# A change to a kernel

A Trainium2 kernel in Tile. Each change is traced through the code before it is run; then its result is given, and at the end why.

## The inputs

From the reference program:

~~~python
D_MODEL = 1024
BATCH = 1
SEQ = 256
DEPTH = 2
GRID_W = 64
CTX_LEN = 256
N_HEADS = 16
HEAD_DIM = D_MODEL // N_HEADS
NA_ROWS = 8
NA_COLS = 16
CONV_WIDTH = 3
FFN_HIDDEN = -(-8 * D_MODEL // (3 * 256)) * 256
EPS = 1e-6
NEG_INF = -1e30
N_MIXERS = 2
N_A = (DEPTH + 1) // 2
N_B = DEPTH // 2
A_HEADS = 4
A_DQK = D_MODEL // 8
A_DV = D_MODEL // 4
A_CHUNK = 64
A_TOK = 2 * A_HEADS * A_DQK + 2 * A_HEADS * A_DV + 2 * A_HEADS
B_HEADS = 16
B_KV_HEADS = 2
B_GROUP = B_HEADS // B_KV_HEADS
B_HD = D_MODEL // 16
B_WINDOW = 128
B_BLOCK = 128
B_TOK = (B_HEADS + 2 * B_KV_HEADS) * B_HD
ROT_DIM = B_HD // 4
ROPE_THETA = 500000.0
N_MEM = 256
M_HEADS = 4
M_HD = D_MODEL // 8
M_Q = M_HEADS * M_HD
A_IN = A_TOK + M_Q
B_IN = B_TOK + M_Q
A_OUT = A_HEADS * A_DV + M_Q
B_OUT = B_HEADS * B_HD + M_Q
D_FF = 256 * ((8 * D_MODEL // 3 + 255) // 256)
_drawn_inputs = setup_inputs
def setup_inputs(seed=0):
    out = dict(first_inputs(seed))
    for name, value in second_inputs(seed + 1).items():
        if name != "x":
            out[name + "_2"] = value
    return out
def setup_inputs(seed=0):
    import zlib
    import numpy as np
    out = dict(_drawn_inputs(seed))
    spreads = {}
    factors = {'attn_q_norm': 8.0,
     'attn_k_norm': 8.0,
     'attn_rpb': 8.0,
     'mem_norm_g_2': 8.0,
     'ffn1_norm_g_2': 4.127,
     'ffn2_norm_g_2': 4.383,
     'xa_q_norm_g_2': 8.0,
     'xa_k_norm_g_2': 8.0,
     'a_h_norm_g_2': 5.836,
     'b_q_norm_g_2': 24.637,
     'b_k_norm_g_2': 27.769,
     'b_sinks_2': 64.0}
    for name, (base, spread) in spreads.items():
        noise = np.random.default_rng([zlib.crc32(name.encode()), seed]).standard_normal(out[name].shape)
        drawn = base * np.exp(spread * noise) if base else spread * noise
        out[name] = __import__('jax').numpy.asarray(drawn.astype(out[name].dtype))
    for name, factor in factors.items():
        out[name] = (out[name] * factor).astype(out[name].dtype)
    return out
~~~

## The kernel

This version passes the check below. Parts that the changes do not touch are left out, as marked.

~~~python
from contextlib import ExitStack
from itertools import chain
import concourse.bass as bass
import concourse.tile as tile
from concourse import mybir
F32 = mybir.dt.float32
F32R = mybir.dt.float32r
I32 = mybir.dt.int32
AF = mybir.ActivationFunctionType
ALU = mybir.AluOpType
AX = mybir.AxisListType
PSUM = bass.MemoryType.PSUM
P = 128
D = 1024
KB = D // P
T = 256
# ... lines 17 to 19 left out
NEG = -1e30
# ... lines 21 to 51 left out
class WeightStream:
    UNIT = 1024
    def __init__(self, net, es, specs, raw_bufs, split_bufs, ahead):
# ... lines 55 to 58 left out
        self.raw_pool = es.enter_context(net.tc.tile_pool(name="wraw", bufs=raw_bufs))
        self.split_pool = es.enter_context(net.tc.tile_pool(name="wsplit", bufs=split_bufs))
# ... lines 61 to 63 left out
        self.raw = []
        self.ready = []
        self.width = 512
    def load(self, upto):
        while self.loaded < min(upto, len(self.specs)):
            ap, nk, ncol, _ = self.specs[self.loaded]
            raw = self.raw_pool.tile([P, self.UNIT], F32, name="wraw", tag="raw")
            self.nc.sync.dma_start(raw[:, : nk * ncol].rearrange("p (k c) -> p k c", k=nk), ap)
            self.raw.append((raw, nk, ncol))
            self.loaded += 1
    def _split(self):
        self.load(self.split + self.raw_bufs)
        raw, nk, ncol = self.raw.pop(0)
        n = nk * ncol
        v = lambda t: t[:, :n].rearrange("p (k c) -> p k c", k=nk)
        if self.specs[self.split][3]:
            self.ready.append((v(raw), None, nk, ncol))
        else:
            hi = self.split_pool.tile([P, self.UNIT], F32R, name="whi", tag="hi")
            lo = self.split_pool.tile([P, self.UNIT], F32R, name="wlo", tag="lo")
            for c0 in range(0, n, self.width):
                cs = slice(c0, min(n, c0 + self.width))
                self.nc.scalar.copy(hi[:, cs], raw[:, cs])
                self.nc.vector.tensor_tensor(lo[:, cs], raw[:, cs], hi[:, cs].bitcast(F32), ALU.subtract)
            self.ready.append((v(hi), v(lo), nk, ncol))
        self.split += 1
    def take(self):
        while self.split < len(self.specs) and self.split <= self.used + self.ahead:
            self._split()
        self.used += 1
        return self.ready.pop(0)
def wspec(w, k0, nk, c0, ncol, raw=False):
    return (w[k0 * P : (k0 + nk) * P, c0 : c0 + ncol].rearrange("(k p) c -> p k c", p=P), nk, ncol, raw)
def cols_units(w, c0, ncol, kblocks, raw=False):
    step = WeightStream.UNIT // ncol
    out = []
    i = 0
    while i < len(kblocks):
        n = 1
        while n < step and i + n < len(kblocks) and kblocks[i + n] == kblocks[i] + n:
            n += 1
        out.append(wspec(w, kblocks[i], n, c0, ncol, raw))
        i += n
    return out
# ... lines 108 to 110 left out
def ada_units(w, j, raw):
    return cols_units(w, j * 512, 512, list(range(8)), raw)
def mix_units(w, parts):
    s = []
    for ks in parts:
        ncol = max(256, WeightStream.UNIT // len(ks))
        for c0 in range(0, D, ncol):
            s += cols_units(w, c0, ncol, ks)
    return s
def ffn_units(w_in, w_out, parts):
    s = []
    for b0, b1 in parts:
        for g in range(b0 // 2, b1 // 2):
            s += cols_units(w_in, g * 256, 256, list(range(8)))
            s += cols_units(w_in, HID + g * 256, 256, list(range(8)))
        for j in range(4):
            s += cols_units(w_out, j * 256, 256, list(range(b0, b1)))
    return s
class Net:
    def __init__(self, tc, a, out, es):
# ... lines 131 to 136 left out
        self.cp = es.enter_context(tc.tile_pool(name="const", bufs=1))
        self.tp = es.enter_context(tc.tile_pool(name="tmp", bufs=8))
        self.rp = es.enter_context(tc.tile_pool(name="rows", bufs=2))
        self.sp = es.enter_context(tc.tile_pool(name="small", bufs=2))
# ... lines 141 to 146 left out
        self.ident = self.k("ident")
# ... lines 148 to 150 left out
        nc.vector.memset(self.mean, 1.0 / D)
        self.X = self.cp.tile([P, KB, T], F32, name="X")
        self.mod = self.cp.tile([P, 2, 48, 2], F32, name="mod")
        self.modA = self.cp.tile([P, 4, KB, 2], F32, name="modA")
    def banks(self, nmain, naux):
        self.psum.close()
        pool = self.tc.tile_pool
        self.pm = self.psum.enter_context(pool(name="pm", bufs=nmain, space=PSUM, reuse_waits="tile"))
        self.pa = self.psum.enter_context(pool(name="pa", bufs=naux, space=PSUM, reuse_waits="tile"))
    def half_banks(self, first):
        self.psum.close()
        self.halves = [self.psum.enter_context(ExitStack()) for _ in range(2)]
# ... lines 163 to 166 left out
    def open_half(self, i, name):
        self.halves[i].close()
        bufs = 1 if name == "pg" else 4
        self.pg[i] = self.halves[i].enter_context(
            self.tc.tile_pool(name=f"{name}{i}", bufs=bufs, space=PSUM, side=("left", "right")[i], reuse_waits="tile"))
    def p(self, name):
        lo, hi = PCOLS[name]
        return self.pk[:, lo:hi]
    def k(self, name):
        lo, hi = CCOLS[name]
# ... lines 177 to 179 left out
    def small(self, n, tag):
        return self.sp.tile([P, n], F32, name=tag, tag=tag)
    def main_bank(self):
        return self.pm.tile([P, 512], F32, name="pm", tag="pm")
    def aux_bank(self):
        return self.pa.tile([P, 512], F32, name="pa", tag="pa")
# ... lines 186 to 191 left out
        mm(ps, ah, bh, start=first, stop=False)
        mm(ps, ah, bl, start=False, stop=False)
        mm(ps, al, bh, start=False, stop=last)
    def split(self, hi, lo, src, scale=None):
        nc = self.nc
        if scale is None:
            nc.scalar.copy(hi, src)
            nc.vector.tensor_tensor(lo, src, hi.bitcast(F32), ALU.subtract)
        else:
            nc.scalar.activation(hi, src, AF.Copy, scale=scale)
            nc.vector.scalar_tensor_tensor(lo, src, scale, hi.bitcast(F32), ALU.mult, ALU.subtract)
    def newton(self, y, a, tag):
# ... lines 204 to 207 left out
        else:
            g, t = self.small(n, tag + "_g"), self.small(n, tag + "_t")
# ... lines 210 to 214 left out
    def wstat(self, pss, xh, xl, kblocks):
        done = 0
        while done < len(kblocks):
            unit = self.ws.take()
            self.wstat_unit(unit, pss, xh, xl, kblocks, done)
            done += unit[2]
    def wstat_unit(self, unit, pss, xh, xl, kblocks, done):
        hi, lo, nk, ncol = unit
        for c in range(ncol // P):
            cs = slice(c * P, (c + 1) * P)
            for kk in range(nk):
                kb = kblocks[done + kk]
                self.mm3(pss[c], hi[:, kk, cs], lo[:, kk, cs], xh[:, kb, :], xl[:, kb, :],
                         done + kk == 0, done + kk == len(kblocks) - 1)
    def xstat_steps(self, bank, tiles, xh, xl, units):
        for i, t in enumerate(tiles):
            ts = slice(t * P, (t + 1) * P)
            ps = bank[:, i * T : (i + 1) * T]
            for kb in range(KB):
                hi, lo, _, _ = units[kb // 4]
                self.mm3(ps, xh[:, kb, ts], xl[:, kb, ts], hi[:, kb % 4, :], lo[:, kb % 4, :], kb == 0, kb == KB - 1)
            yield 2.6
    def pair_unit(self, unit, pss, x2, done, nblocks):
        hi, lo, nk, ncol = unit
        for c in range(ncol // P):
            cs = slice(c * P, (c + 1) * P)
            for kk in range(nk):
                self.nc.tensor.matmul(pss[c], hi[:, kk, cs], x2[:, done + kk], start=done + kk == 0, stop=False)
            for kk in range(nk):
                self.nc.tensor.matmul(pss[c][:, 0, :], lo[:, kk, cs], x2[:, done + kk, 0, :], start=False, stop=done + kk == nblocks - 1)
    def take2(self):
        return [self.ws.take(), self.ws.take()]
    def xstat(self, bank, xh, xl):
        for _ in self.xstat_steps(bank, range(2), xh, xl, self.take2()):
            pass
    def partial(self, kblocks, yh, yl, evac, bank=None):
        j = 0
        while j < KB // 2:
            units = [self.ws.take()]
            ncol = units[0][3]
            while sum(u[2] for u in units) < len(kblocks):
                units.append(self.ws.take())
            banks = [(bank or self.main_bank)() for _ in range(ncol // T)]
            for c in range(ncol // P):
                done = 0
                for hi, lo, nk, _ in units:
                    for kk in range(nk):
                        kb = kblocks[done + kk]
                        cs = slice(c * P, (c + 1) * P)
                        self.mm3(banks[c // 2][:, (c % 2) * T : (c % 2 + 1) * T], hi[:, kk, cs], lo[:, kk, cs], yh[:, kb, :], yl[:, kb, :],
                                 done + kk == 0, done + kk == len(kblocks) - 1)
                    done += nk
# ... lines 267 to 270 left out
    def squares(self, src, acc):
        nc = self.nc
        sq = self.tmp()
        n = src.shape[-1] if len(src.shape) == 2 else src.shape[1] * src.shape[2]
        v = sq[:, :n]
        nc.scalar.activation(v if len(src.shape) == 2 else v.rearrange("p (a t) -> p a t", a=src.shape[1]), src, AF.Square)
        new = self.rp.tile([P, 512], F32, name="acc", tag="acc")
        if acc is None:
            nc.vector.tensor_copy(new[:, :n], v)
        else:
            nc.vector.tensor_tensor(new[:, :n], acc[:, :n], v, ALU.add)
        return new
    def rstd_cols(self, accs, ntile, tag):
        nc = self.nc
        ps = self.aux_bank()
        for t in range(ntile):
            for i, acc in enumerate(accs):
                nc.tensor.matmul(ps[:, t : t + 1], acc[:, t * P : (t + 1) * P], self.mean[:, 0:1],
                                 start=i == 0, stop=i == len(accs) - 1)
        m = self.small(4, "rc_m")
        nc.vector.tensor_scalar(m[:, :ntile], ps[:, :ntile], EPS, None, ALU.add)
        r = self.small(4, tag)
        self.newton(r[:, :ntile], m[:, :ntile], "rc")
        return r
    def rows_from_cols(self, r, ntile):
        nc = self.nc
        dg = self.tmp()
        for t in range(ntile):
            nc.vector.tensor_scalar(dg[:, t * P : (t + 1) * P], self.ident, r[:, t : t + 1], None, ALU.mult)
        ps = self.aux_bank()
        nc.tensor.matmul(ps[:, : ntile * P], self.ones, dg[:, : ntile * P], start=True, stop=True)
        return ps
    def rstd_rows(self, acc, ps):
# ... lines 304 to 308 left out
        R = self.rp.tile([P, T], F32, name="R", tag="R", bufs=1)
        self.newton(R, m, "rr")
        return R
    def gained(self, j, gain, x2, acc):
        for kb in (2 * j, 2 * j + 1):
            self.split(x2[:, kb, 0, :], x2[:, kb, 1, :], self.X[:, kb, :], gain[:, kb : kb + 1])
        return self.squares(self.X[:, 2 * j : 2 * j + 2, :], acc)
    def ada_start(self):
        nc = self.nc
        sil = self.sil = self.cp.tile([P, 16], F32, name="sil")
        self.ada_plan = AdaPlan()
        self.ada_pending = []
        nc.scalar.activation(sil, self.pk[:, 0:16], AF.Silu)
        self.c4 = self.cp.tile([P, KB, 4], F32R, name="c4")
        for v in range(2):
            s = sil[:, 8 * v : 8 * v + 8]
            self.split(self.c4[:, :, 2 * v], self.c4[:, :, 2 * v + 1], s)
    def ada_fast(self, layer, j):
        nc = self.nc
        ps = self.aux_bank()
        done = 0
        while done < KB:
            hi, lo, nk, _ = self.ws.take()
            for kk in range(nk):
                kb = done + kk
                nc.tensor.matmul(ps[0:4, :], self.c4[:, kb, :], hi[:, kk, :], start=kb == 0, stop=False)
                nc.tensor.matmul(ps[0:4, :], self.c4[:, kb, :], lo[:, kk, :], start=False, stop=kb == KB - 1)
            done += nk
            if done < KB:
                yield
        row = self.tmp()
        nc.scalar.copy(row[0:4, :], ps[0:4, :])
        yield
        pt = self.aux_bank()
        for b in range(4):
            nc.tensor.transpose(pt[:, 4 * b : 4 * b + 4], row[0:4, b * P : (b + 1) * P], self.ident[0:4, 0:4])
        m = self.mod[:, layer, 4 * j : 4 * j + 4, :]
        bias = self.p(f"b_ada{layer}")[:, 4 * j : 4 * j + 4, None].to_broadcast([P, 4, 2])
        col = self.small(16, "ada_col")
        nc.vector.tensor_copy(col, pt[:, :16])
# ... lines 349 to 362 stand in the diff
        ps = self.aux_bank()
        sil = self.sil.rearrange("p (v k) -> p k v", v=2)
        done = 0
        while done < KB:
            w, _, nk, _ = self.ws.take()
            for kk in range(nk):
                nc.tensor.matmul(ps[0:2, :], sil[:, done + kk, :], w[:, kk, :], start=done + kk == 0, stop=done + kk == KB - 1)
            done += nk
            if done < KB:
                yield
        row = self.tmp()
        nc.scalar.copy(row[0:2, :], ps[0:2, :])
        yield
# ... lines 376 to 415 stand in the diff
                pass
        self.ada_pending = []
    def mod_scale(self, layer, which, half):
        nv = 2 - layer * which
        hs = slice(4 * half, 4 * half + 4)
        g = self.p(("norm_mix" if which == 0 else "norm_ffn") + str(layer))[:, hs, None].to_broadcast([P, 4, nv])
        sc = self.mod[:, layer, (3 * which + 1) * 8 + 4 * half : (3 * which + 1) * 8 + 4 * half + 4, 0:nv]
        self.nc.vector.scalar_tensor_tensor(self.modA[:, 2 * layer + which, hs, 0:nv], sc, 1.0, g, ALU.add, ALU.mult)
    def mvec(self, layer, piece, kb, v):
        return self.mod[:, layer, piece * 8 + kb, v : v + 1]
    def row_stats(self, accs, keep=None):
        r = self.rstd_cols(accs, 2, "rcol")
        R = self.rows_from_cols(r, 2)[:, :T]
        if keep is not None:
            self.nc.scalar.copy(keep, R)
            return keep
        return R
    def modulate(self, layer, which, v, src, R, blocks, xh, xl):
        nc = self.nc
        a = self.modA[:, 2 * layer + which, :, :]
        i = 0
        while i < len(blocks):
            n = 1 if i < 2 else 2
            kb = blocks[i]
            t = self.tmp()[:, : n * T].rearrange("p (k t) -> p k t", k=n)
            nc.vector.tensor_tensor(t, src[:, kb : kb + n, :], R[:, None, :].to_broadcast([P, n, T]), ALU.mult)
            for c in range(n):
                nc.scalar.activation(t[:, c, :], t[:, c, :], AF.Identity, bias=self.mvec(layer, 3 * which, kb + c, v),
                                     scale=a[:, kb + c, v : v + 1])
            self.split(xh[:, kb : kb + n, :], xl[:, kb : kb + n, :], t)
# ... lines 446 to 452 stand in the diff
        if not accs:
# ... lines 454 to 460 stand in the diff
        nc = self.nc
        first = True
        k8 = list(range(8))
        for part, (b0, b1) in enumerate(parts):
            for g in range(b0 // 2, b1 // 2):
                gate = [self.main_bank() for _ in range(2)]
                up = [self.main_bank() for _ in range(2)]
                if first:
                    units = [self.ws.take() for _ in range(4)]
                    for v in range(2):
                        vs = slice(v * T, (v + 1) * T)
                        for i, dst in enumerate((gate, up)):
                            for h in range(2):
                                self.wstat_unit(units[2 * i + h], [d[:, vs] for d in dst], xh[:, :, vs], xl[:, :, vs], k8, 4 * h)
                else:
                    self.wstat(gate, xh, xl, k8)
                    between("hid", g, 0)
                    self.wstat(up, xh, xl, k8)
                for c in range(2):
                    blk = 2 * g + c - b0
                    sg = self.tmp()
                    nc.scalar.activation(sg, gate[c], AF.Silu)
                    s = self.tmp()
                    nc.vector.tensor_tensor(s, up[c], sg, ALU.mult)
                    self.split(sh[:, blk, :], sl[:, blk, :], s)
# ... lines 486 to 490 left out
            if part == len(parts) - 1:
                for v in range(2):
                    vs = slice(v * T, (v + 1) * T)
                    for j in range(4):
                        ps = [self.main_bank()[:, :T] for _ in range(2)]
                        self.wstat(ps, sh[:, :, vs], sl[:, :, vs], kall)
                        for c in range(2):
                            evac(part, j, c, ps[c], v)
            else:
                for j in range(4):
                    ps = [self.main_bank() for _ in range(2)]
                    self.wstat(ps, sh, sl, kall)
# ... lines 503 to 506 left out
    def ffn_pairs(self, hp, x2, rows, evac, first):
        nc = self.nc
        s2 = hp.tile([P, HB, 2, T], F32R, name="s2")
        wide = lambda tag, bufs: hp.tile([P, 4, T], F32, name=tag, tag=tag, bufs=bufs)
        two = lambda t: t.rearrange("p (c t) -> p c t", c=2)
        self.half_banks(first)
        self.ws.width = WeightStream.UNIT
        env = {}
        def hidden(g, ps):
# ... lines 516 to 519 left out
            if rows is not None:
                nc.vector.tensor_tensor(h, h, env["R"][:, None, :].to_broadcast([P, 4, T]), ALU.mult)
# ... lines 522 to 529 left out
        behind = iter(())
        ps = self.group_banks()
        for g in range(HB // 2):
            after = None
            for u in range(4):
                unit = self.ws.take()
                self.pair_unit(unit, [ps[:, u // 2 * 2 + c] for c in range(2)], x2, u % 2 * 4, KB)
                next(behind, None)
# ... lines 538 to 541 left out
            behind = hidden(g, ps)
            next(behind)
            if g < HB // 2 - 1:
                ps = after if after is not None else self.group_banks()
        for j in range(4):
            if j % 2 == 0:
                i = self.turn
                self.turn = 1 - i
                self.open_half(i, "po")
            pss = [self.pg[i].tile([P, 2, T], F32, name="po", tag="po") for _ in range(2)]
            done = 0
            while done < HB:
                unit = self.ws.take()
                self.pair_unit(unit, pss, s2, done, HB)
                next(behind, None)
                done += unit[2]
            for c in range(2):
                evac(2 * j + c, pss[c])
        self.ws.width = 512
ADA_FIRST = (0, 2, 1, 3)
ADA_DIRECT = (0, 2)
ADA_UNITS = {("conv", 0, 1): 2, ("conv", 0, 2): 4}
ADA_UNITS.update({("conv", g, n): 2 for g in range(1, 4) for n in range(3)})
ADA_UNITS.update({("hid", g, n): 2 for g in range(10) for n in range(2)})
# ... lines 566 to 579 stand in the diff
    k8 = list(range(8))
    for i in range(2):
        s += ada_units(w[0], ADA_FIRST[i], ADA_FIRST[i] in ADA_DIRECT)
    for k0 in (0, 4):
        for c0 in (1024, 2048):
            s += cols_units(a["conv_w_in"], c0, 256, k8[k0 : k0 + 4])
        if k0 == 0:
            for i in range(2, 4):
                s += ada_units(w[0], ADA_FIRST[i], ADA_FIRST[i] in ADA_DIRECT)
    plan = AdaPlan()
    for g in range(4):
        for n, c0 in enumerate((1024, 2048, 0)):
# ... lines 592 to 600 stand in the diff
            up = cols_units(a["ffn_w_in"][0], HID + g * 256, 256, k8)
            if g == 0:
                s += gate + up + plan.specs(w, "hid", g, 0)
            else:
                s += gate + plan.specs(w, "hid", g, 0) + up
            s += plan.specs(w, "hid", g, 1)
        for v in range(1 + (part == len(FFN0_PARTS) - 1)):
            for j in range(4):
                s += cols_units(a["ffn_w_out"][0], j * 256, 256, list(range(b0, b1)))
                if part == 0:
                    s += plan.specs(w, "out", j)
    for q in range(4):
        for c0 in (0, 1024, 2048):
            s += cols_units(a["attn_w_qkv"], c0 + q * 256, 256, list(range(8)))
    s += mix_units(a["attn_w_out"], [[0, 1, 2, 3]])
    for c0 in (0, 256):
        s += cols_units(a["mem_w_kv"], c0, 256, list(range(8)))
    s += mix_units(a["attn_w_out"], [[4, 5], [6, 7]])
    for c0 in (512, 768):
        s += cols_units(a["mem_w_kv"], c0, 256, list(range(8)))
    s += ffn_units(a["ffn_w_in"][1], a["ffn_w_out"][1], [(0, HB)])
    full = [(0, HB)]
    s += ffn_units(a["ffn1_w_in"][0], a["ffn1_w_out"][0], full)
    wa = a["a_w_in"]
    for c0 in (3080, 3336):
        s += cols_units(wa, c0, 256, list(range(8)))
    s.append(wspec(wa, 0, 8, 3072, 8))
    for h in range(4):
        for c0 in ((0, 512) if h == 0 else (256, 768) if h == 2 else ()) + (1024, 2048):
            s += cols_units(wa, c0 + (h * 256 if c0 in (1024, 2048) else 0), 256, list(range(8)))
# ... lines 631 to 634 left out
    for c0 in (1280, 1536, 1024, 0, 256, 512, 768):
        s += cols_units(wb, c0, 256, list(range(8)))
# ... lines 637 to 639 left out
def conv_block(net):
    nc, tc = net.nc, net.tc
    xh, xl = net.xh, net.xl
    both = (net.X, net.C)
    vsl = (slice(0, T), slice(T, 2 * T))
    k8 = list(range(8))
    early = ExitStack()
    xr = early.enter_context(tc.tile_pool(name="xr", bufs=1)).tile([P, KB, 512], F32, name="xr")
    chunk = {j: net.ada_direct(0, j) if j in ADA_DIRECT else net.ada_fast(0, j) for j in ADA_FIRST}
    def units(i, n):
        for _ in range(n):
            next(chunk[ADA_FIRST[i]], None)
    def diagonal(v):
        acc = None
        for j in range(4):
            acc = net.squares(both[v][:, 2 * j : 2 * j + 2, :], acc)
        r = net.rstd_cols([acc[:, :T], acc[:, T:]], 2, "rcol")
        dg = net.tmp()[:, :T]
        for t in range(2):
            nc.vector.tensor_scalar(dg[:, t * P : (t + 1) * P], net.ident, r[:, t : t + 1], None, ALU.mult)
        return dg
    def normalise(v, dg):
        R = net.aux_bank()[:, :T]
        nc.tensor.matmul(R, net.ones, dg, start=True, stop=True)
        for j in range(4):
            nc.vector.tensor_tensor(xr[:, 2 * j : 2 * j + 2, vsl[v]], both[v][:, 2 * j : 2 * j + 2, :],
                                    R[:, None, :].to_broadcast([P, 2, T]), ALU.mult)
    def modulate(half):
        net.mod_scale(0, 0, half)
        a = net.modA[:, 0, :, :]
        for kb in range(4 * half, 4 * half + 4):
            t = net.tmp()
            for v in range(2):
                nc.scalar.activation(t[:, vsl[v]], xr[:, kb, vsl[v]], AF.Identity, bias=net.mvec(0, 0, kb, v), scale=a[:, kb, v : v + 1])
            net.split(xh[:, kb, :], xl[:, kb, :], t)
    net.ws.load(2)
    net.load_halves(net.C, net.a["ctxT"])
    dx = diagonal(0)
    units(0, 2)
    normalise(0, dx)
    dc = diagonal(1)
    units(0, 2)
    normalise(1, dc)
    units(1, 4)
    units(0, 1)
    units(1, 1)
    modulate(0)
    first = [net.ws.take() for _ in range(2)]
    units(2, 4)
    units(3, 4)
    units(2, 1)
    units(3, 1)
    pcu = [[net.main_bank() for _ in range(2)] for _ in range(2)]
    for i in range(2):
        net.wstat_unit(first[i], pcu[i], xh, xl, k8, 0)
    modulate(1)
    early.close()
    for i in range(2):
        net.wstat_unit(net.ws.take(), pcu[i], xh, xl, k8, 4)
    with tc.tile_pool(name="hid0", bufs=1) as hp, tc.tile_pool(name="ada", bufs=2) as net.adap:
        sh = hp.tile([P, 12, 512], F32R, name="sh")
        sl = hp.tile([P, 12, 512], F32R, name="sl")
        with tc.tile_pool(name="conv", bufs=1) as zp:
            zs = [zp.tile([P, 2, T + 2], F32, name=f"z{i}") for i in range(2)]
# ... lines 704 to 706 left out
            for g in range(4):
                if g == 0:
                    pc, pu = pcu
                else:
                    pc = [net.main_bank() for _ in range(2)]
                    net.wstat(pc, xh, xl, k8)
                    net.ada_at("conv", g, 0)
                    pu = [net.main_bank() for _ in range(2)]
                    net.wstat(pu, xh, xl, k8)
                net.ada_at("conv", g, 1)
                pb = [net.main_bank() for _ in range(2)]
                net.wstat(pb, xh, xl, k8)
                for c in range(2):
                    kb = 2 * g + c
                    z = zs[c]
                    cs = net.tmp()
                    nc.scalar.copy(cs, pc[c])
                    v = lambda t: t.rearrange("p (a t) -> p a t", a=2)
                    nc.vector.tensor_tensor(z[:, :, 1 : T + 1], v(pu[c]), v(cs), ALU.mult)
                    t = net.tmp()
                    nc.scalar.activation(v(t), z[:, :, 0:T], AF.Copy, scale=cw[:, kb : kb + 1])
                    nc.vector.scalar_tensor_tensor(v(t), z[:, :, 1 : T + 1], cw[:, 8 + kb : 9 + kb], v(t), ALU.mult, ALU.add)
                    nc.vector.scalar_tensor_tensor(v(t), z[:, :, 2 : T + 2], cw[:, 16 + kb : 17 + kb], v(t), ALU.mult, ALU.add)
                    y = net.tmp()
# ... lines 731 to 749 stand in the diff
            for i in range(2) if v is None else (v,):
                net.gated_add(0, 5, kb, i, both[i], ps[:, vsl[i]] if v is None else ps)
                if part == len(FFN0_PARTS) - 1:
                    state[i] = net.block_squares(both[i], kb, state.get(i, []))
                    if kb == KB - 1:
                        if i == 0:
                            net.ada_flush()
                            for half in range(2):
                                net.mod_scale(1, 0, half)
                        net.modulate(1, 0, i, both[i], net.row_stats(state[i]), k8, xh[:, :, vsl[i]], xl[:, :, vsl[i]])
        net.ffn(xh, xl, sh, sl, FFN0_PARTS, evac, net.ada_at)
WAIT = object()
RATIO_ATT = 0.54
RATIO_TAIL = 0.6
RATIO_A = 0.5
RATIO_B = 1.3
COST_B = 1.5
def weave(main, side, ratio):
    done = [0.0, 0.0]
    seq = [main, side]
    live = [True, True]
    waits = 0
    other = False
    while any(live):
# ... lines 774 to 776 left out
        c = next(seq[i], None)
# ... lines 778 to 782 left out
        elif c is not WAIT:
            done[i] += c
def head_rstd(net, banks, heads, hd, tag, rc=None):
    nc = net.nc
    n = len(banks) * heads
    ss = net.small(n, tag + "_s")
    for i, b in enumerate(banks):
        sq = net.tmp()[:, : heads * hd]
        nc.scalar.activation(sq if len(b.shape) == 2 else sq.rearrange("p (t c) -> p t c", t=b.shape[1]), b, AF.Square)
        nc.vector.tensor_reduce(ss[:, i * heads : (i + 1) * heads], sq.rearrange("p (h d) -> p h d", h=heads), AX.X, ALU.add)
    r = net.small(n, tag + "_r")
# ... lines 794 to 796 left out
    else:
        t = rc.shape[1]
        rc2 = net.small(t, tag + "_q")
        nc.vector.tensor_tensor(rc2, rc, rc, ALU.mult)
        spread = lambda x: x[:, None, :, None].to_broadcast([P, len(banks), t, heads // t])
# ... lines 802 to 808 left out
def head_scale(net, dst, src, r, heads, hd):
    net.nc.vector.tensor_tensor(dst.rearrange("p (h d) -> p h d", h=heads), src.rearrange("p (h d) -> p h d", h=heads),
                                r[:, :, None].to_broadcast([P, heads, hd]), ALU.mult)
def attention_block(net):
    nc, tc, a = net.nc, net.tc, net.a
    xh, xl = net.xh, net.xl
    k8 = list(range(8))
    net.ctx_pool.close()
    net.banks(3, 5)
    with ExitStack() as es:
        op = es.enter_context(tc.tile_pool(name="attn1", bufs=1))
        heads_pool = es.enter_context(ExitStack())
        ap = heads_pool.enter_context(tc.tile_pool(name="attn", bufs=2))
# ... lines 822 to 824 left out
        bias_tile = op.tile([P, NBIAS + 1, T], F32, name="bias")
        nc.gpsimd.memset(bias_tile[:, NBIAS, :], 0.0)
        def load_bias(i):
            if i < 32:
                nc.sync.dma_start(bias_tile[:, i % NBIAS, :], a["bias"][i // 4 * 2 + i % 2, i // 2 % 2])
# ... lines 830 to 835 left out
        def project(q4):
# ... lines 837 to 840 left out
            qb = net.main_bank()
# ... lines 842 to 846 left out
            kb = [net.main_bank()]
            yield from net.xstat_steps(kb[0], (0, 1), xh, xl, ku)
            pt = net.aux_bank()
            for t in range(2):
                for pr in range(2):
                    nc.tensor.transpose(pt[:, pr * T + t * P : pr * T + (t + 1) * P],
                                        qn[:, t * T + pr * P : t * T + (pr + 1) * P], net.ident)
            net.split(qh, ql, pt.rearrange("p (a t) -> p a t", a=2), gq)
            vb = []
            if q4 == 0:
                vu = net.take2()
                vb.append(net.main_bank())
                yield from net.xstat_steps(vb[0], (0, 1), xh, xl, vu)
                kb.append(net.aux_bank())
            else:
                kb.append(net.main_bank())
# ... lines 863 to 865 left out
            for i in range(2):
                kn.append(net.tmp())
                head_scale(net, kn[i], kb[i], kr[:, i, :], 8, 64)
            if q4 > 0:
                vu = net.take2()
                vb.append(net.main_bank())
                yield from net.xstat_steps(vb[0], (0, 1), xh, xl, vu)
            vb.append(net.main_bank())
            yield from net.xstat_steps(vb[1], (2, 3), xh, xl, vu)
            for pr in range(2):
                pt = net.aux_bank()
                for t in range(4):
                    nc.tensor.transpose(pt[:, t * P : (t + 1) * P],
                                        kn[t // 2][:, (t % 2) * T + pr * P : (t % 2) * T + (pr + 1) * P], net.ident)
                net.split(kh[:, pr, :], kl[:, pr, :], pt, gk)
            vh = ap.tile([P, 4, T], F32R, name="vh", tag="vh", bufs=1)
            vl = ap.tile([P, 4, T], F32R, name="vl", tag="vl", bufs=1)
# ... lines 883 to 886 left out
        def attend(q4):
            kh, kl, qh, ql, vh, vl = quarter[q4]
            exs, pts = {}, {}
            def scores(j):
                pr, t = divmod(j, 2)
                qs = slice(t * P, (t + 1) * P)
                banks = [net.aux_bank() for _ in range(2)]
                for i, (q, k) in enumerate(((qh, kh), (qh, kl), (ql, kh))):
                    for e in range(2):
                        rs = slice(64 * e, 64 * e + 64)
                        nc.tensor.matmul(banks[e], q[rs, pr, qs], k[rs, pr, :], start=i == 0, stop=i == 2)
                for e in range(2):
# ... lines 899 to 902 left out
                    st = net.small(4, "at_s")
# ... lines 904 to 906 left out
                    nc.scalar.activation(ex, lg, AF.Exp, bias=st[:, 1:2], scale=-1.0, accum_out=st[:, 2:3])
# ... lines 908 to 913 left out
            def turn(j, e):
# ... lines 915 to 918 left out
                pp = net.aux_bank()
                for b in range(4):
                    nc.tensor.transpose(pp[:, b * P : (b + 1) * P], ex[:, b * P : (b + 1) * P], net.ident)
                qs = slice(t * P, (t + 1) * P)
                net.split(pts[e][0][:, :, qs], pts[e][1][:, :, qs], pp.rearrange("p (b q) -> p b q", b=4))
            def values(pr, e):
                pth, ptl = pts[e]
                o = net.aux_bank()[:, :T]
                vs = slice(pr * P, (pr + 1) * P)
                for b in range(4):
                    net.mm3(o, vh[:, b, vs], vl[:, b, vs], pth[:, b, :], ptl[:, b, :], b == 0, b == 3)
                rs = slice(64 * e, 64 * e + 64)
# ... lines 931 to 943 left out
        for _ in project(0):
# ... lines 945 to 947 left out
        x2, m2 = (net.xp.tile([P, KB * 512], F32R, name=n, tag=n).rearrange("p (k a t) -> p k a t", k=KB, a=2) for n in ("xh", "xl"))
        mh, ml = m2[:, :, 0, :], m2[:, :, 1, :]
        r = memory_in(net, mh, ml)
        sq = {"accs": []}
        def add(j, bank, squares=False):
            for c in range(2):
                net.gated_add(1, 2, 2 * j + c, 0, net.X, bank[:, c * T : (c + 1) * T])
                if squares:
                    sq["accs"] = net.block_squares(net.X, 2 * j + c, sq["accs"])
# ... lines 957 to 963 left out
        for _ in net.partial([6, 7], oh, ol, lambda j, b: add(j, b, True)):
            pass
        accs = sq["accs"]
    mkp = net.es.enter_context(tc.tile_pool(name="memv", bufs=1, side="right", reuse_waits="tile"))
    net.mvh = mkp.tile([P, 2, 512], F32R, name="mvh")
    net.mvl = mkp.tile([P, 2, 512], F32R, name="mvl")
    nx2 = net.open_x()
    for half in range(2):
        net.mod_scale(1, 1, half)
    rx = net.rstd_cols(accs, 2, "rcol")
    values = memory_values(net, mh, ml, r)
    for _ in range(3):
        next(values)
    net.modulate(1, 1, 0, net.X, net.rows_from_cols(rx, 2)[:, :T], k8, x2[:, :, 0, :], x2[:, :, 1, :])
    for _ in values:
        pass
    with tc.tile_pool(name="hid1", bufs=1, reuse_waits="tile") as hp:
        g1 = net.p("ffn1_g0")
        st = {"acc": None}
        def evac(kb, ps):
            for i in range(2):
                net.gated_add(1, 5, kb, 0, net.X, ps[:, i, :])
# ... lines 986 to 992 left out
    acc = None
# ... lines 994 to 999 left out
        acc = net.squares(m, acc)
    return net.rstd_cols([acc[:, :T], acc[:, T:]], 2, "mcol")
def memory_keys(net, mh, ml, r):
    nc = net.nc
    kns = []
    for half in range(2):
        bank = net.main_bank()
        net.xstat(bank, mh, ml)
        kr = head_rstd(net, [bank], 4, P, "mk", r[:, :2])
        kns.append(net.tmp())
        head_scale(net, kns[half], bank, kr[:, 0, :], 4, P)
        yield 5.2
    for half in range(2):
        pts = net.aux_bank()
        for t in range(2):
            for h in range(2):
                nc.tensor.transpose(pts[:, h * T + t * P : h * T + (t + 1) * P],
                                    kns[half][:, t * T + h * P : t * T + (h + 1) * P], net.ident)
        nc.scalar.copy(net.mk[:, 2 * half : 2 * half + 2, :], pts.rearrange("p (h m) -> p h m", h=2))
        yield 0.4
def memory_values(net, mh, ml, r):
    for half in range(2):
        bank = (net.aux_bank if half else net.main_bank)()
        yield from net.xstat_steps(bank, range(2), mh, ml, net.take2())
        for t in range(2):
            cs = slice(half * T, (half + 1) * T)
            net.split(net.mvh[:, t, cs], net.mvl[:, t, cs], bank[:, t * T : (t + 1) * T], r[:, t : t + 1])
def ffn2(net, x2, acc, gain, first, last=False, rope=False):
# ... lines 1028 to 1030 left out
    with tc.tile_pool(name="hid", bufs=1) as hp:
        if rope:
            rope_tables(net, hp)
        def evac(kb, ps):
            x = net.X[:, kb, :]
# ... lines 1036 to 1072 left out
    net.mq = (qh, ql, gc, rq)
    yield 0.5
def memory_heads(net, mp, yh, yl):
    nc = net.nc
    qh, ql, gc, rq = net.mq
    exs, pts, kk = {}, {}, {}
    def keys(h):
        kk[h] = (mp.tile([P, T], F32R, name="mkh", tag="mkh", bufs=2), mp.tile([P, T], F32R, name="mkl", tag="mkl", bufs=2))
        net.split(kk[h][0], kk[h][1], net.mk[:, h, :], gc)
    def scores(h):
# ... lines 1083 to 1094 left out
        for t in range(2):
            nc.scalar.activation(ex[:, t * T : (t + 1) * T], s[:, t * T : (t + 1) * T], AF.Exp,
                                 bias=st[:, 2 + t : 3 + t], scale=r2[:, t : t + 1], accum_out=st[:, 4 + t : 5 + t])
# ... lines 1098 to 1118 left out
    for step in range(6):
# ... lines 1120 to 1142 left out
    for _ in net.partial(ks, yh, yl, add, net.aux_bank):
        pass
    return nx2, st["acc"]
def mixer_a(net, x2, acc, gain):
    nc, tc = net.nc, net.tc
    xh, xl = x2[:, :, 0, :], x2[:, :, 1, :]
    net.banks(4, 4)
    k8 = list(range(8))
    with tc.tile_pool(name="mixa", bufs=1) as mp:
# ... lines 1152 to 1154 left out
        done = set()
# ... lines 1156 to 1169 left out
        def gates(rc):
            gp = net.main_bank()
            hi, lo, _, _ = net.ws.take()
# ... lines 1173 to 1177 left out
            pt = net.aux_bank()
# ... lines 1179 to 1220 left out
        with tc.tile_pool(name="mixm", bufs=1) as mm:
# ... lines 1222 to 1267 left out
            def heads():
# ... lines 1269 to 1273 left out
                for h in range(4):
# ... lines 1275 to 1321 left out
                    pt = net.aux_bank()
# ... lines 1323 to 1333 left out
def rope_tables(net, mp):
# ... lines 1335 to 1353 left out
    hi = mp.tile([P, 16], F32, name="hi16")
# ... lines 1355 to 1361 left out
    cs = mp.tile([P, 32], F32, name="cs")
# ... lines 1363 to 1371 left out
    net.cos, net.sin = v(16), v(0)
def mixer_b(net, x2, acc, gain):
    nc, tc = net.nc, net.tc
    xh, xl = x2[:, :, 0, :], x2[:, :, 1, :]
    net.banks(4, 4)
    with tc.tile_pool(name="mixb", bufs=1) as mp:
# ... lines 1378 to 1380 left out
        done = set()
# ... lines 1382 to 1414 left out
                w = [mp.tile([P, 2, heads, 16], F32, name="rp", tag=f"rp{i}{heads}", bufs=2) for i in range(2)]
# ... lines 1416 to 1421 left out
        with tc.tile_pool(name="mixm", bufs=1) as mm:
# ... lines 1423 to 1430 left out
            def project():
# ... lines 1432 to 1449 left out
                def queries(pair, qn):
                    for i in range(2):
# ... lines 1452 to 1455 left out
                        pt = net.aux_bank()
# ... lines 1457 to 1549 left out
def network(tc, a, out, es):
    net = Net(tc, a, out, es)
    nc = net.nc
    net.ws = WeightStream(net, es, stream_specs(a), 5, 4, 2)
    net.load_halves = lambda dst, src: [nc.sync.dma_start(dst[:, 4 * h : 4 * h + 4, :], src[512 * h : 512 * h + 512, :].rearrange("(k p) t -> p k t", p=P))
                               for h in range(2)]
    net.load_halves(net.X, a["xT"])
    net.mk = net.cp.tile([P, 4, T], F32, name="mk")
    net.x_pool = es.enter_context(ExitStack())
    net.xp = net.x_pool.enter_context(tc.tile_pool(name="xp", bufs=1))
    net.xh = net.xp.tile([P, KB * 512], F32R, name="xh", tag="xh").rearrange("p (k t) -> p k t", k=KB)
    net.xl = net.xp.tile([P, KB * 512], F32R, name="xl", tag="xl").rearrange("p (k t) -> p k t", k=KB)
    net.ctx_pool = es.enter_context(ExitStack())
    cpool = net.ctx_pool.enter_context(tc.tile_pool(name="ctx", bufs=1))
    net.C = cpool.tile([P, KB, T], F32, name="C")
    net.ada_start()
    conv_block(net)
    def open_x():
        net.xp2 = es.enter_context(tc.tile_pool(name="xp2", bufs=1, side="right", reuse_waits="tile"))
        return net.next_x()
    def next_x():
        return net.xp2.tile([P, KB, 2, T], F32R, name="x2", tag="x2")
    net.open_x = open_x
    net.next_x = next_x
    x2, acc = attention_block(net)
    net.rope = net.cp.tile([P, 32], F32, name="rope")
    x2, acc = ffn2(net, x2, acc, net.p("mix_g0"), 1, rope=True)
    x2, acc = mixer_a(net, x2, acc, net.p("ffn2_g0"))
    x2, acc = ffn2(net, x2, acc, net.p("ffn1_g1"), 0)
    x2, acc = ffn2(net, x2, acc, net.p("mix_g1"), 1)
    x2, acc = mixer_b(net, x2, acc, net.p("ffn2_g1"))
    ffn2(net, x2, acc, None, 0, last=True)
def host_arrays(inputs):
# ... lines 1583 to 1593 left out
        lo, hi = PCOLS[name]
# ... lines 1595 to 1614 left out
    for n in ("q", "k"):
        g = f[f"b_{n}_norm_g_2"][0]
        half = np.concatenate([np.ones(16, np.float32), g[16:]])
# ... lines 1618 to 1636 left out
    col = np.arange(64)
# ... lines 1638 to 1644 left out
    bias = np.where(ok[cl[:, None], cl[None, :]][None], rpb[:, dr, dc[cl[:, None], cl[None, :]]], np.float32(NEG))
# ... lines 1646 to 1674 left out
~~~

## The check

Each version is built for the chip and then run in the instruction-level simulator with its race detector on. The run must end, and the outputs must be finite and agree with the reference within bounds. A version can fail by a data race, a semaphore race, a deadlock, NaN or inf, wrong values, a read of memory that it has not written, or a refusal by the build. The simulator fills memory that was never written with NaN and refuses most reads of bytes that still belong to an earlier tile. Tile gives a tile its slot at its first write; tiles of one tag take their slots in the order in which the code first writes them, while other ready work may be reordered; a deadlock over slots is found when the kernel is built. The race detector takes semaphore waits and drains, with what follows from them, as order. Queue order serves between TensorE's matmuls and transposes, except in the row-tile case below; on another engine it does not order a compute instruction's write after an earlier compute instruction's read, whatever the distance. It also counts as data races, when nothing orders them, two engines on one PSUM bank and 32-partition quadrant, reads included; two matmuls from different row tiles of one tiling mode into one bank and quadrant; and two Pool instructions in which different Q7 cores both read or both write the same 16 partitions, the cores being counted from each operand's start partition. A wait on an engine's compute instruction covers its earlier compute instructions. Most reads of SBUF or PSUM bytes last written under another tensor's name are refused, padding included.

## Change 1, to the kernel above

~~~diff
--- before.py
+++ after.py
@@ -349,14 +349,12 @@
         cv = col.rearrange("p (b v s) -> p b v s", b=4, v=2)
         nc.vector.tensor_tensor(m, cv[:, :, :, 0], cv[:, :, :, 1], ALU.add)
         nc.vector.tensor_tensor(m, m, bias, ALU.add)
-    def mod_chunk(self, layer, j, vecs):
-        bias = self.p(f"b_ada{layer}")[:, 4 * j : 4 * j + 4, None].to_broadcast([P, 4, vecs])
-        return self.mod[:, layer, 4 * j : 4 * j + 4, 0:vecs], bias
     def ada_columns(self, layer, j, row):
         pt = self.aux_bank()
         for b in range(4):
             self.nc.tensor.transpose(pt[:, 2 * b : 2 * b + 2], row[0:2, b * P : (b + 1) * P], self.ident[0:2, 0:2])
-        m, bias = self.mod_chunk(layer, j, 2)
+        bias = self.p(f"b_ada{layer}")[:, 4 * j : 4 * j + 4, None].to_broadcast([P, 4, 2])
+        m = self.mod[:, layer, 4 * j : 4 * j + 4, :]
         self.nc.vector.tensor_tensor(m, pt[:, :8].rearrange("p (b v) -> p b v", b=4), bias, ALU.add)
     def ada_direct(self, layer, j):
         nc = self.nc
@@ -376,40 +374,34 @@
         self.ada_columns(layer, j, row)
     def ada_slow(self, layer, j, vecs):
         nc = self.nc
-        accs = [self.adap.tile([P, 512], F32, name="ada_acc", tag=f"acc{v}") for v in range(vecs)]
-        done = 0
-        while done < KB:
-            w, _, nk, _ = self.ws.take()
-            for kk in range(nk):
-                kb = done + kk
-                for v, eng in zip(range(vecs), (nc.vector, nc.gpsimd)):
-                    c = self.sil[:, 8 * v + kb : 8 * v + kb + 1]
-                    if kb == 0:
-                        eng.tensor_scalar(accs[v], w[:, kk, :], c, None, ALU.mult)
-                    elif v == 0:
-                        eng.scalar_tensor_tensor(accs[v], w[:, kk, :], c, accs[v], ALU.mult, ALU.add)
-                    else:
-                        t = self.adap.tile([P, 512], F32, name="ada_t", tag="t")
-                        eng.tensor_scalar(t, w[:, kk, :], c, None, ALU.mult)
-                        eng.tensor_tensor(accs[v], accs[v], t, ALU.add)
-            done += nk
+        accs = [self.adap.tile([P, D], F32, name="ada_acc", tag=f"acc{v}") for v in range(vecs)]
+        for kb in range(KB):
+            w = self.ws.take()[0][:, 0, :]
+            for v in range(vecs):
+                c = self.sil[:, 8 * v + kb : 8 * v + kb + 1]
+                if kb == 0:
+                    nc.vector.tensor_scalar(accs[v], w, c, None, ALU.mult)
+                else:
+                    nc.vector.scalar_tensor_tensor(accs[v], w, c, accs[v], ALU.mult, ALU.add)
             yield
-        col = self.small(8, "ada_sum")
+        col = self.small(16, "ada_sum")
         for v in range(vecs):
-            pt = self.aux_bank()
-            for b in range(4):
-                nc.tensor.transpose(pt[:, b * P : (b + 1) * P], accs[v][:, b * P : (b + 1) * P], self.ident)
-            nc.vector.tensor_reduce(col[:, 4 * v : 4 * v + 4], pt.rearrange("p (b k) -> p b k", b=4), AX.X, ALU.add)
-        m, bias = self.mod_chunk(layer, j, vecs)
-        nc.vector.tensor_tensor(m, col[:, : 4 * vecs].rearrange("p (v b) -> p b v", b=4), bias, ALU.add)
+            for h in range(2):
+                pt = self.aux_bank()
+                for b in range(4):
+                    nc.tensor.transpose(pt[:, b * P : (b + 1) * P], accs[v][:, (4 * h + b) * P : (4 * h + b + 1) * P], self.ident)
+                o = 8 * v + 4 * h
+                nc.vector.tensor_reduce(col[:, o : o + 4], pt.rearrange("p (b k) -> p b k", b=4), AX.X, ALU.add)
+        bias = self.p(f"b_ada{layer}")[:, 8 * j : 8 * j + 8, None].to_broadcast([P, 8, vecs])
+        nc.vector.tensor_tensor(self.mod[:, layer, 8 * j : 8 * j + 8, 0:vecs], col[:, : 8 * vecs].rearrange("p (v b) -> p b v", b=8), bias, ALU.add)
     def ada_at(self, *step):
         self.ada_pending = [g for g in self.ada_pending if next(g, WAIT) is None]
-        for layer, j, i in self.ada_plan.at(step):
-            if i == 0:
-                self.ada_chunk = self.ada_slow(layer, j, ada_vecs(layer, j))
-            next(self.ada_chunk)
-            if i == 3:
-                self.ada_pending.append(self.ada_chunk)
+        for layer, j, kb in self.ada_plan.at(step):
+            if kb == 0:
+                self.ada_piece = self.ada_slow(layer, j, ada_vecs(layer, j))
+            next(self.ada_piece)
+            if kb == KB - 1:
+                self.ada_pending.append(self.ada_piece)
     def ada_flush(self):
         for g in self.ada_pending:
             for _ in g:
@@ -446,7 +438,7 @@
             i += n
     def gated_add(self, layer, piece, kb, v, dst, ps):
         self.nc.vector.scalar_tensor_tensor(dst[:, kb, :], ps, self.mvec(layer, piece, kb, v), dst[:, kb, :], ALU.mult, ALU.add)
-    def block_squares(self, src, kb, accs):
+    def block_squares(self, src, kb, accs, pool=None):
         nc = self.nc
         sq = self.tmp()[:, :T]
         nc.scalar.activation(sq, src[:, kb, :], AF.Square)
@@ -454,7 +446,7 @@
             return [sq]
         if kb == KB - 1:
             return accs + [sq]
-        new = self.rp.tile([P, 512], F32, name="acc1", tag="acc")[:, :T]
+        new = (pool or self.rp).tile([P, 512], F32, name="acc1", tag="acc", bufs=2)[:, :T]
         nc.vector.tensor_tensor(new, accs[0], sq, ALU.add)
         return [new]
     def ffn(self, xh, xl, sh, sl, parts, evac, between):
@@ -566,14 +558,14 @@
 ADA_UNITS.update({("out", j): 4 for j in range(4)})
 class AdaPlan:
     def __init__(self):
-        chunks = [(0, j) for j in range(4, 12)] + [(1, j) for j in range(12)]
-        self.units = iter([(layer, j, i) for layer, j in chunks for i in range(4)])
+        pieces = [(0, j) for j in range(2, 6)] + [(1, j) for j in range(6)]
+        self.units = iter([(layer, j, kb) for layer, j in pieces for kb in range(KB)])
     def at(self, step):
         return [next(self.units) for _ in range(ADA_UNITS.get(step, 0))]
     def specs(self, w, *step):
-        return [ada_units(w[layer], j, True)[i] for layer, j, i in self.at(step)]
+        return [wspec(w[layer], kb, 1, j * D, D, True) for layer, j, kb in self.at(step)]
 def ada_vecs(layer, j):
-    return 2 if layer == 0 or j < 4 else 1
+    return 2 if layer == 0 or j < 2 else 1
 def stream_specs(a):
     s = []
     w = a["w_ada"]
@@ -592,9 +584,8 @@
             if g > 0 or n == 2:
                 s += cols_units(a["conv_w_in"], c0 + g * 256, 256, k8)
             s += plan.specs(w, "conv", g, n)
-    for v in range(2):
-        for g in range(4):
-            s += cols_units(a["conv_w_out"], g * 256, 256, k8)
+    for g in (0, 1, 2, 3, 2, 3):
+        s += cols_units(a["conv_w_out"], g * 256, 256, k8)
     for part, (b0, b1) in enumerate(FFN0_PARTS):
         for g in range(b0 // 2, b1 // 2):
             gate = cols_units(a["ffn_w_in"][0], g * 256, 256, k8)
@@ -731,19 +722,24 @@
                     nc.vector.tensor_tensor(y, pb[c], t, ALU.mult)
                     net.split(sh[:, kb, :], sl[:, kb, :], y)
                 net.ada_at("conv", g, 2)
+            accs = [[], []]
+            def conv_out(g, streams):
+                cs = slice(streams[0] * T, (streams[-1] + 1) * T)
+                ps = [net.main_bank()[:, : T * len(streams)] for _ in range(2)]
+                net.wstat(ps, sh[:, :, cs], sl[:, :, cs], k8)
+                for c in range(2):
+                    for i, v in enumerate(streams):
+                        net.gated_add(0, 2, 2 * g + c, v, both[v], ps[c][:, vsl[i]])
+                        accs[v] = net.block_squares(both[v], 2 * g + c, accs[v], (None, zp)[v])
+            net.ada_flush()
+            for g in range(2):
+                conv_out(g, (0, 1))
+            for half in range(2):
+                net.mod_scale(0, 1, half)
             for v in range(2):
-                accs = []
-                for g in range(4):
-                    ps = [net.main_bank()[:, :T] for _ in range(2)]
-                    net.wstat(ps, sh[:, :, vsl[v]], sl[:, :, vsl[v]], k8)
-                    for c in range(2):
-                        net.gated_add(0, 2, 2 * g + c, v, both[v], ps[c])
-                        accs = net.block_squares(both[v], 2 * g + c, accs)
-                if v == 0:
-                    net.ada_flush()
-                    for half in range(2):
-                        net.mod_scale(0, 1, half)
-                net.modulate(0, 1, v, both[v], net.row_stats(accs), k8, xh[:, :, vsl[v]], xl[:, :, vsl[v]])
+                for g in range(2, 4):
+                    conv_out(g, (v,))
+                net.modulate(0, 1, v, both[v], net.row_stats(accs[v]), k8, xh[:, :, vsl[v]], xl[:, :, vsl[v]])
         state = {}
         def evac(part, j, c, ps, v):
             kb = 2 * j + c
~~~

### Trace

1. Hunks in diff order.
 - `mod_chunk` is removed; `ada_columns` builds `bias` and `m` inline with 2 vectors.
 - `ada_slow` works on 1024-wide pieces: tags `acc0`/`acc1` become [P, D], tag `t` and the Pool instructions go, `ada_sum` grows from 8 to 16 columns, and there are two aux banks per vector.
 - `ada_at` counts `kb` 0..7 instead of `i` 0..3.
 - `block_squares` gets a `pool` argument and `bufs=2` on tag `acc`.
 - `AdaPlan` deals pieces of 8 units; `specs` gives one k-block of 1024 columns; `ada_vecs` uses `j < 2`.
 - `stream_specs` lists `conv_w_out` groups as (0, 1, 2, 3, 2, 3).
 - `conv_block`: groups 0 and 1 of the output product take both streams at 512 columns, and groups 2 and 3 go per stream. The flush moves before all of them.

2. Removed names. `mod_chunk` had callers in `ada_columns` and `ada_slow`, both rewritten. `self.ada_chunk` lived only in `ada_at`. In `ada_columns`, `self.mod[:, layer, 4*j:4*j+4, :]` is [P,4,2], which is what `0:vecs` gave with vecs=2. This closes.

3. Does the unit count still come out? Supply was 8+12 = 20 chunks of 4, or 80. Now it is 4+6 = 10 pieces of 8, or 80. Demand from `ADA_UNITS`: conv 2+4+9·2 = 24, hid 20·2 = 40, out 4·4 = 16, total 80. No `next(self.units)` runs dry.

4. Are weights taken in the order in which they are streamed? Both plans iterate the same list at the same steps. Each unit is `wspec(w[layer], kb, 1, j * D, D, True)`, with nk·ncol = 1024 = `UNIT`, so the raw tile fits exactly. `self.ws.take()[0][:, 0, :]` is [P,1024]. The generator takes once and yields once per `kb`. For `conv_w_out`, each group of 256 columns is 2 units of 4 blocks, and `wstat` takes until `done` = 8. The code consumes g=0, g=1 (both streams), then v=0: 2, 3, then v=1: 2, 3. That equals (0,1,2,3,2,3).

5. Trips of `ada_slow`, piece (0,2). Conv steps (0,1) and (0,2) give kb 0–1 and 2–5, and (1,0) gives 6–7. At kb=0 `tensor_scalar` writes all 1024 columns of `accs[v]`; at kb 1–7 it is updated in place over an identical pattern. At kb=7 the generator yields and joins `ada_pending`. The next `ada_at` resumes it; it runs to its end, `next(g, WAIT)` gives `WAIT`, and it is dropped.

6. Is each piece complete before its first read? Conv's 24 units are exactly pieces 2, 3 and 4 of layer 0. The last joins the pending list at conv (3,2), and `net.ada_flush()` stands before `conv_out(0, (0, 1))`. `gated_add(0, 2, ...)` reads piece 2, `mod_scale(0, 1, half)` reads (3+1)·8, which is piece 4, and `modulate` reads piece 3. All were written. Piece 5 takes units 24–31 in hid g=0 and g=1 and is finished by the following `ada_at`. If the unprinted `FFN0_PARTS` begins with the 12 blocks that `sh` can hold, that precedes the first `gated_add(0, 5, ...)`; earlier the same 24 units covered chunks 4–9 and the same 8 covered chunks 10–11, so the deadline has not moved. Layer 1 pieces 0 and 1 carry 2 vectors, as `mod_scale(1, 0, half)` needs with nv=2.

7. Is the final column arithmetic right? `accs[v][p, n]` holds the sum over kb for row p. Transposing block 4h+b and reducing along the free axis gives, on partition n mod 128, the sum over p. It lands in `col[:, 8*v + 4*h + b]`. With vecs=2 the view `"p (v b) -> p b v", b=8` covers 16 columns; with vecs=1 it covers 8. The target `8*j : 8*j+8` is [P,8,vecs], matching `bias`. Column offset j·1024 agrees with block 8·j. All 512 columns of `pt` are written by four transposes before the reduce reads them. No NaN source appears.

8. Slots of `acc0`/`acc1`. Pool `ada` has bufs=2. Piece n's transposes are written into the program at the `ada_at` after its kb=7, before piece n+2 first writes that tag. No slot waits on a later reader in a cycle. Aux tiles are taken and consumed one after another by `tensor_reduce`.

9. Raw tiles: with ahead=2, splitting index u+2 loads index u+6, which may take the slot of u+1, whose reader is traced later. Can that cycle? The DMA of u+6 may have to wait for the reader of u+1. That reader needs the DMA of u+1, the `sil` column and the accumulator, none of which depends on u+6. It closes. Only VectorE reads these raw tiles now, so the old Pool accesses vanish along with their waits.

10. Operands: `scalar_tensor_tensor` reads F32 SBUF `w`, a [P,1] pointer scalar and `accs[v]`, and writes `accs[v]`. The tensors start at partition 0, so the quadrant hazard in the Trainium skill's "VectorE: DVE Perf Modes" page does not arise. The two-port overlap warning concerns partially shifted operands; here input and output coincide.

11. `conv_out` PSUM. `ps` is [P,512] for both streams, one 2 KiB bank, the largest that the Trainium skill's "PSUM — Partial Sum Buffer" page permits. One accumulation group per bank: start at the first block, stop after kb=7. `gated_add` reads the two halves on VectorE after the group. With one stream `ps` is [P,256], `cs` is `vsl[v]`, and `vsl[i]` with i=0 is 0:256. The index is `i`, not `v`, so stream 1 reads the columns that were written.

12. Do interleaved `accs` overwrite each other? kb=0 leaves a tmp square per stream, consumed at kb=1; few of the 8 tmp slots are held. From kb=1 on, stream 0 alternates two slots of `rp`'s `acc`, while stream 1 alternates two slots in `zp`. Stream 1's partial sum waits through stream 0's groups 2–3 and `modulate`, but no other instruction writes `zp`'s `acc`. Had both used `rp`, two chains would share two slots; `(None, zp)[v]` prevents that. At kb=7 `accs + [sq]` goes to `row_stats`, still inside `zp`'s block.

13. `bufs=2` on `rp` equals that pool's default, so `squares`' tiles of the same tag agree. Does `modulate` for v=0 clobber anything that v=1 still reads? It writes `xh[:, :, 0:T]`, whereas stream 1's products read `sh`/`sl`. It closes.

14. Space. `ada` goes from 3·2·2 = 12 KiB to 2·2·4 = 16 KiB; `zp` gains 4 KiB. Printed residents at this point in KiB: raw 20, split 32, X 8, mod and small constants about 1, mk 4, tmp 16, rows about 5, xh/xl 32, C 8, sh/sl 48, ada 16, zs 4, acc 4: about 198. The constant pack, small tags and a few hidden lines are unprinted, so no total can be formed. The usable figure is about 208 KiB, leaving about 10 KiB for them. `xr` (16 KiB) is closed before `hid0` opens. Some risk of a refusal remains.

15. Weighing. Unit counts, stream order, completion before use, shapes and slots all agree. The only open matter is the unprinted part of the SBUF total, a possible build refusal. The riskiest new access is stream 1's sum held across stream 0's tail; `accs[v] = net.block_squares(..., (None, zp)[v])` closes it by giving it its own slots. The forecast is a pass.

Verdict before the run: it passes the check (chance of passing: 84 in 100).

### Result

The version passed the check.

## Why change 1 passed

A near version deadlocked:

~~~text
DeadlockException: Deadlock detected!
Tile acc1_1668 (needed by I-1669, InstTensorTensor from kernel.py::450) is waiting for a slot of tag 'acc' of pool 'rows' (bufs=2); all of that tag's slots are held by acc1_1592, acc1_1597.
Tile whi_2334 (needed by I-2336, InstTensorCopy from kernel.py::86) is waiting for a slot of tag 'hi' of pool 'wsplit' (bufs=4); all of that tag's slots are held by whi_1970, whi_2002, whi_2100, whi_2108.
Tile wraw_2418 (needed by I-2419, InstDMACopy from kernel.py::71) is waiting for a slot of tag 'raw' of pool 'wraw' (bufs=5); all of that tag's slots are held by wraw_2114, wraw_2116, wraw_2332, wraw_2342, wraw_2408.
[cut]
~~~

From that version to this one:

~~~diff
--- before.py
+++ after.py
@@ -439,5 +439,5 @@
     def gated_add(self, layer, piece, kb, v, dst, ps):
         self.nc.vector.scalar_tensor_tensor(dst[:, kb, :], ps, self.mvec(layer, piece, kb, v), dst[:, kb, :], ALU.mult, ALU.add)
-    def block_squares(self, src, kb, accs):
+    def block_squares(self, src, kb, accs, pool=None):
         nc = self.nc
         sq = self.tmp()[:, :T]
@@ -447,5 +447,5 @@
         if kb == KB - 1:
             return accs + [sq]
-        new = self.rp.tile([P, 512], F32, name="acc1", tag="acc")[:, :T]
+        new = (pool or self.rp).tile([P, 512], F32, name="acc1", tag="acc", bufs=2)[:, :T]
         nc.vector.tensor_tensor(new, accs[0], sq, ALU.add)
         return [new]
@@ -731,5 +731,5 @@
                     for i, v in enumerate(streams):
                         net.gated_add(0, 2, 2 * g + c, v, both[v], ps[c][:, vsl[i]])
-                        accs[v] = net.block_squares(both[v], 2 * g + c, accs[v])
+                        accs[v] = net.block_squares(both[v], 2 * g + c, accs[v], (None, zp)[v])
             net.ada_flush()
             for g in range(2):
~~~

The change runs two sums of squares at once, so slots of tag `acc` are where it could most easily break. Each update, `nc.vector.tensor_tensor(new, accs[0], sq, ALU.add)`, writes a fresh tile while reading the old one, so one chain needs two slots while it steps. At kb=0 each stream keeps only its `sq`. At kb=1 each stream takes one `acc` tile, and from kb=2 each needs a second.

In the near version both chains used `rows`, which has two slots. The message shows them held by acc1_1592 and acc1_1597, likely the two kb=1 tiles, while acc1_1668 waits for a slot; it is needed by I-1669, an InstTensorTensor: stream 0's kb=2 add. That add is the last reader of stream 0's tile, and it cannot run without a third slot. Stream 1's tile is read only by its own kb=2 add, whose tile comes later in the same tag. Neither slot can free. The `whi` and `wraw` waits look like followers.

The rule is from the message and Tile: a tile holds its slot until its last use is done, here the read by the next add. Here `(None, zp)[v]` gives stream 1 its own two slots. The code before the change used `rows` alone, but ran the streams one after the other, so only one chain was alive.

On a chip. No chip run of this version is shown, and a pass in the simulator leaves that open.

The trace in hindsight. Step 12 decided it: it found that both chains on `rp` would share two slots, and named `(None, zp)[v]` as the protection. It put the danger as an overwrite; the near version shows a deadlock found at the build, but its closing holds.

Recounted: 24 + 40 + 16 = 80 units, 10 pieces of 8, and the 198 KiB sum in step 14.

Step 6 rested on the unprinted `FFN0_PARTS`, and step 14 on unprinted constants and small tags. The pass settles both for this build: the pools fit, and the simulated outputs agreed.

To carry over. When a change interleaves two running sums that were sequential, count the slots of their shared tag: where each step holds old and new tiles together, two live chains on a two-slot tag deadlock unless one gets its own slots or the tag gets a third.
